# A change to a kernel

A Trainium2 kernel in raw Bass. Each change is traced through the code before it is run; then its result is given, and at the end why.

## The inputs

From the reference program:

~~~python
D_MODEL = 1024
BATCH = 1
SEQ = 1024
DEPTH = 2
N_MIXERS = 2
GRID_W = 64
N_MEM = 256
MEM_HEADS = 4
MEM_DH = 64
MEM_W = MEM_HEADS * MEM_DH
NA_HEADS = 12
NA_DH = 64
NA_W = NA_HEADS * NA_DH
WIN_H_MAX = 8
WIN_W = 16
ML_HEADS = 4
ML_DH = 192
ML_W = ML_HEADS * ML_DH
CONV_K = 5
CHUNK = 128
MIX_W = NA_W + MEM_W
N_EXPERTS = 16
N_GROUPS = 4
EXPERTS_PER_GROUP = N_EXPERTS // N_GROUPS
TOP_K = 2
D_EXPERT = 512
MOE_BLOCK = 128
ALPHA = (2 * DEPTH) ** 0.25
BETA = (8 * DEPTH) ** -0.25
LN_EPS = 1e-5
PLE_DIM = 256
MIX_WIDTH = D_MODEL
N_EVEN = (DEPTH + 1) // 2
N_ODD = DEPTH // 2
DEEPNORM_ALPHA = (2.0 * DEPTH) ** 0.25
DEEPNORM_BETA = (8.0 * DEPTH) ** -0.25
RMS_EPS = 1e-6
DN_HEADS = 4
DN_DK = 128
DN_DV = 128
DN_WIDTH = DN_HEADS * DN_DV
DN_QKV = 2 * DN_HEADS * DN_DK + DN_WIDTH
DN_AB = 4 * DN_HEADS
DN_CONV = 5
DN_CHUNK = 64
RK_HEADS = 8
RK_HEAD = 64
RK_WIDTH = RK_HEADS * RK_HEAD
RK_DECAY_LORA = 64
RK_ICLR_LORA = 64
RK_GN_EPS = 64e-5
HY_WIDTH = MIX_WIDTH
HY_EMB = 33
def setup_inputs(seed=0):
    out = dict(first_inputs(seed))
    for name, value in second_inputs(seed + 1).items():
        if name != "x":
            out[name + "_2"] = value
    return out
def setup_inputs(seed=0):
    import zlib
    import numpy as np
    out = dict(_drawn_inputs(seed))
    spreads = {}
    factors = {'mem_ln_g': 4.582,
     'mem_ln_b': 4.002,
     'na_rpb': 4.897,
     'ml_conv_b': 2.885,
     'ml_norm_g': 2.966,
     'ml_skip': 5.053,
     'dn_a_log_2': 2.898,
     'dn_norm_2': 64.0,
     'rk_w2_2': 40.085,
     'rk_a0_2': 8.0,
     'rk_a2_2': 3.065,
     'rk_k_k_2': 64.0,
     'rk_k_a_2': 57.161,
     'rk_r_k_2': 3.724,
     'rk_ln_w_2': 64.0,
     'rk_ln_b_2': 64.0,
     'hy_conv_b_2': 8.0,
     'hy_ffn_w1_2': 4.371,
     'hy_ffn_b1_2': 8.0,
     'hy_ffn_w2_2': 4.643,
     'hy_ffn_b2_2': 8.0,
     'hy_ffn_w3_2': 4.418,
     'hy_ffn_b3_2': 8.0,
     'hy_ffn_freq_2': 8.0,
     'hy_ffn_out_2': 4.542,
     'hy_deltas_2': 8.0,
     'ple_norm_2': 4.457,
     'ln_g_2': 4.137,
     'ln_b_2': 4.024}
    for name, (base, spread) in spreads.items():
        noise = np.random.default_rng([zlib.crc32(name.encode()), seed]).standard_normal(out[name].shape)
        drawn = base * np.exp(spread * noise) if base else spread * noise
        out[name] = jnp.asarray(drawn.astype(out[name].dtype))
    for name, factor in factors.items():
        out[name] = (out[name] * factor).astype(out[name].dtype)
    return out
~~~

## The kernel

This version passes the check below. Parts that the changes do not touch are left out, as marked.

~~~python
from contextlib import ExitStack, contextmanager
import numpy as np
import concourse.bass as bass
from concourse import mybir
ALU = mybir.AluOpType
ACT = mybir.ActivationFunctionType
F32 = mybir.dt.float32
I32 = mybir.dt.int32
AX = mybir.AxisListType.X
P = 128
BANK = 512
POOL_SEMS = []
# ... lines 13 to 19 left out
    def sb(self, name, shape, dt=F32):
        return self.ctx.enter_context(self.nc.sbuf_tensor(f"{self.name}_{name}", shape, dt))
# ... lines 22 to 44 left out
def product(nc, name, rhs, w, out, tile=P, unroll=2):
    K, F = w.shape
    N = rhs.shape[2]
# ... lines 48 to 61 left out
        stored = [s.pool_sem(f"stored{b}") for b in bufs]
# ... lines 63 to 106 left out
        self.rhs, self.tiles = rhs, tiles
# ... lines 108 to 111 left out
        self.products, self.kept = s.sem("products"), s.sem("kept")
# ... lines 113 to 145 left out
def project_tm(nc, name, xT, w, out, cblock):
    D, F = w.shape
    T = xT.shape[2]
    KD, NT, NB = D // P, T // P, F // cblock
# ... lines 150 to 155 left out
        w_loaded, products, copied, stored, turns = (s.sem(n) for n in ("w_loaded", "products", "copied", "stored", "turns"))
# ... lines 157 to 187 left out
def memory_keys(nc, mem, g, b, w_kv, ident, mem_kT_out, mem_v_out):
    M, D = mem.shape
    W2 = w_kv.shape[1]
    MT, KD, W = M // P, D // P, W2 // 2
# ... lines 192 to 205 left out
        m_loaded, w_loaded, chain, variances, roots, normed, turned, mT_ready, keys, values, kept, stored = (
            s.sem(n) for n in ("m_loaded", "w_loaded", "chain", "variances", "roots", "normed", "turned", "mT_ready", "keys",
                               "values", "kept", "stored"))
# ... lines 209 to 262 left out
def memory_attention(nc, name, q_rows, mem_kT_in, mem_v_in, ident, out_rows):
    T = q_rows.shape[1]
    DH = 64
    M = mem_kT_in.shape[2]
    SCALE = float(DH) ** -0.5
    steps = [(i, j) for i in range(T // P) for j in range(2)]
    N = len(steps)
# ... lines 270 to 281 left out
        q_loaded, scores, maxima, exps, probs, turned, probs_T, outs, kept, chain, stored = (
            s.sem(n) for n in ("q_loaded", "scores", "maxima", "exps", "probs", "turned", "probs_T", "outs", "kept", "chain", "stored"))
# ... lines 284 to 359 left out
def neighbourhood_attention(nc, hT, v_tm, bias, mask, ident, out_rows):
    T = hT.shape[1]
    DH, GW, WH = 64, 64, 8
    R = T // GW
    W = v_tm.shape[1]
    PAIRS = W // P
# ... lines 366 to 374 left out
    with Stage(nc, "na") as s:
# ... lines 376 to 390 left out
        mask_loaded, biased, scores, maxima, exps, probs, turned, probs_T, outs, kept, chain, stored, passed = (
            s.sem(n) for n in ("mask_loaded", "biased", "scores", "maxima", "exps", "probs", "turned", "probs_T",
                               "outs", "kept", "chain", "stored", "passed"))
        CH = 1 + 3 * R
# ... lines 395 to 509 left out
def project_and_norm(nc, name, mixedT, w, x_tm, alpha, xT, ident, g, b):
    D, F = w.shape
# ... lines 512 to 524 left out
        gb_loaded, products, added, variances, roots, normed, turned, kept, chain = (
            s.sem(n) for n in ("gb_loaded", "products", "added", "variances", "roots", "normed", "turned", "kept", "chain"))
# ... lines 527 to 590 left out
def add_and_norm(nc, name, x_rows, x_tm, place, y_rows, alpha, xT, ident, g, b):
    NT, D = x_tm.shape[1], x_tm.shape[2]
# ... lines 593 to 604 left out
        gb_loaded, used, variances, roots, scales, centred, normed, turned, kept, chain = (
            s.sem(n) for n in ("gb_loaded", "used", "variances", "roots", "scales", "centred", "normed", "turned", "kept", "chain"))
# ... lines 607 to 681 left out
SLOTS = 64
# ... lines 683 to 685 left out
def route(nc, name, xT, x_tm, router_w, router_b, tri, x_rows, tables):
    expert, fresh, place, token, weight = tables
    NT, T = x_tm.shape[1], xT.shape[2]
    KD, E = xT.shape[1], router_w.shape[1]
    G, GS = 4, E // 4
    BIG = 1e30
    NB = expert.shape[1]
    NL = NB // 2
    with Stage(nc, name) as s:
        rw = s.sb("rw", [P, KD, E])
        rb = s.sb("rb", [P, E])
# ... lines 697 to 705 left out
        one = s.sb("one", [P, NT])
# ... lines 707 to 713 left out
        passed = s.sb("passed", [P, NB, E])
# ... lines 715 to 860 left out
def expert_blocks(nc, name, tables, w_gate, w_up, w_down, ident, x_rows, y_rows):
    expert, fresh, place, token, weight = tables
    E, KD, F = w_gate.shape[0], w_gate.shape[1] // P, w_gate.shape[2]
    KF, D = w_down.shape[1] // P, w_down.shape[2]
    NB = expert.shape[1]
# ... lines 866 to 869 left out
    with Stage(nc, name + "e") as s:
# ... lines 871 to 902 left out
        with s.block() as block:
# ... lines 904 to 941 left out
            def _(pe):
                half = [slice(l * SLOTS, (l + 1) * SLOTS) for l in lanes]
# ... lines 944 to 1186 left out
def mlstm_scan(nc, qT, kT, kx, vx, ab, ident, masks, h_out):
# ... lines 1188 to 1190 left out
    U = 2 * HEADS
# ... lines 1192 to 1196 left out
    units = [(d, h) for d in range(2) for h in range(HEADS)]
    with Stage(nc, "ms") as s:
# ... lines 1199 to 1204 left out
        at = s.sb("at", [P, 3, U])
        am = s.sb("am", [P, U, P])
        wt = s.sb("wt", [P, U, P])
        M = s.sb("M", [P, U])
# ... lines 1209 to 1222 left out
        with s.block() as block:
# ... lines 1224 to 1284 left out
            def _(dve):
# ... lines 1286 to 1291 left out
                CH = 25
                with dve.Fori(0, NC) as t:
# ... lines 1294 to 1305 left out
                    for d in range(2):
                        r = slice(d * HEADS, (d + 1) * HEADS)
                        link(dve.tensor_tensor(wt[:, r, :], mk[:, 2 + d:3 + d, :].to_broadcast([P, HEADS, P]), xp[:, r, :], ALU.subtract))
                        last = P - 1 if d == 0 else 0
# ... lines 1310 to 1350 left out
def head_norm_gate(nc, name, h_sum, heads, eps, g, gate_rows, out_rows, ident, ctile, rms, skip=None, xc_rows=None,
# ... lines 1352 to 1357 left out
    with Stage(nc, name) as s:
# ... lines 1359 to 1375 left out
        with s.block() as block:
# ... lines 1377 to 1412 left out
            def _(dve):
# ... lines 1414 to 1416 left out
                for n in range(NT):
                    dve.wait_ge(b_loaded, 16 * n + 16)
                    dve.tensor_tensor(a[:, n, :], a[:, n, :], b[:, n % 2, :], ALU.add).then_inc(summed, 1)
                    dve.wait_ge(summed, n + 1)
# ... lines 1421 to 1468 left out
CK = 64
EXP_HALF = float(np.exp(-0.5))
class UnitInverse:
    PE, ACTS, DVES = 8, 6, 7
    def __init__(self, s, name, G, blk, eye, banks):
        self.G, self.blk, self.eye = G, blk, eye
# ... lines 1475 to 1478 left out
        self.products, self.by_act, self.by_dve, self.passed = (s.sem(f"{name}{n}") for n in ("products", "by_act", "by_dve", "passed"))
    def wide(self, x):
        return x.rearrange("p (a s) -> p a s", a=1).to_broadcast([P, self.G, CK])
    def tensor(self, pe, t, level):
# ... lines 1483 to 1495 left out
        if acts:
            pe.wait_ge(self.by_act, t * self.ACTS + acts)
        pe.wait_ge(self.by_dve, t * self.DVES + dves)
        pe.sem_inc(self.passed, 1)
        if level == 1:
            prod(self.pa, self.DT, self.D)
            last = prod(self.pb, self.D, self.DT)
        elif level == 2:
            prod(self.pa, self.D2T, self.D2)
            prod(self.pb, self.D2, self.D2T)
            last = prod(self.pc, self.D2, self.R)
        elif level == 3:
            prod(self.pa, self.D4T, self.D4)
            last = prod(self.pc, self.D4, self.R)
        elif level == 4:
            last = prod(self.pc, self.D8, self.R)
        elif level == 5:
            turn(self.pa, self.R)
            prod(self.pb, self.R, self.N)
            last = prod(self.pc, self.N, self.R)
        elif level == 6:
            last = prod(self.pa, self.MT, self.M)
        elif level == 7:
            last = prod(self.pc, self.M2, self.Z)
        else:
            last = prod(self.pa, self.Q, self.Z)
        last.then_inc(self.products, 1)
    def scalar(self, act, t, level):
        pairs = {1: ((self.D2, self.pa),), 2: ((self.D4, self.pa), (self.D4T, self.pb)), 3: ((self.D8, self.pa),),
                 5: ((self.M, self.pb), (self.Q, self.pa)), 6: ((self.M2, self.pa),), 8: ((self.inv_T, self.pa),)}[level]
        act.wait_ge(self.products, t * self.PE + level)
        for out, x in pairs:
            c = act.activation(out[:], x, ACT.Copy)
        c.then_inc(self.by_act, 1)
    def vector_start(self, dve, link):
# ... lines 1531 to 1533 left out
        dve.tensor_tensor(self.R[:], self.wide(self.eye[:]), self.DT[:], ALU.subtract).then_inc(self.by_dve, 1)
    def vector(self, dve, t, level, link):
        dve.wait_ge(self.products, t * self.PE + level)
        if level == 1:
            dve.tensor_copy(self.D2T[:], self.pb).then_inc(self.by_dve, 1)
        elif level <= 4:
            dve.wait_ge(self.by_dve, t * self.DVES + level)
            dve.tensor_tensor(self.R[:], self.R[:], self.pc, ALU.add).then_inc(self.by_dve, 1)
        elif level == 5:
            link(dve.tensor_copy(self.MT[:], self.pc))
            dve.tensor_tensor(self.Z[:], self.wide(self.eye[:]), self.MT[:], ALU.subtract).then_inc(self.by_dve, 1)
# ... lines 1545 to 1547 left out
def delta_inputs(nc, xT, w_qkv, w_gate, gate_rows, conv_w, ab, dt_bias, a_log, consts, ident, kqT_out, kx_out, vx_out, gt, etot):
    T = xT.shape[2]
    NT = T // P
    columns = lambda w: list(w.rearrange("(k p) (i f) -> i p k f", p=P, f=P)[i] for i in range(w.shape[1] // P))
    tiles = columns(w_qkv) + columns(w_gate)
    N, NI = len(tiles), w_qkv.shape[1] // P
# ... lines 1554 to 1558 left out
    with Stage(nc, "di") as s:
# ... lines 1560 to 1577 left out
        stored = [s.sem(f"stored{b}") for b in range(3)]
# ... lines 1579 to 1585 left out
        with s.block() as block:
# ... lines 1587 to 1648 left out
            def _(act):
# ... lines 1650 to 1660 left out
                for i in range(N + 2):
# ... lines 1662 to 1674 left out
                    if j in turning:
# ... lines 1676 to 1679 left out
                        act.activation(to[:, n % 2], tp[:], ACT.Copy).then_inc(turned_used, 1)
# ... lines 1681 to 1688 left out
            def _(dve):
# ... lines 1690 to 1709 left out
                dve.tensor_tensor(gt[:, :, 3, :], gv[1], gt[:, :, 0, :], ALU.subtract).then_inc(g4, 1)
# ... lines 1711 to 1735 left out
def rwkv_inputs(nc, xT, w_in, w_gate, gate_rows, mu, w0, a0, k_k, k_a, r_k, w2, a2, consts, resets, f_out, vT_out, bonus_out, pcs):
    W = vT_out.shape[0]
    T = xT.shape[2]
    PAIRS = W // P
    LR = w2.shape[1]
# ... lines 1741 to 1746 left out
    N = GATE + PAIRS
    tiles = [w_v[:, :, 3 * W:3 * W + 2 * LR], w_v[:, :, 3 * W + 2 * LR:3 * W + 3 * LR]]
    tiles += [w_v[:, :, i * W + p * P:i * W + (p + 1) * P] for p in range(PAIRS) for i in range(3)]
    tiles += [gate_v[:, :, p * P:(p + 1) * P] for p in range(PAIRS)]
    with Stage(nc, "ri") as s:
# ... lines 1752 to 1773 left out
        rows = Products(s, xT, tiles)
# ... lines 1775 to 1779 left out
        stored, v_stored, bonus_stored = (s.pool_sem(n) for n in ("stored", "v_stored", "bonus_stored"))
        with s.block() as block:
            @block.sync
            def _(sp):
                rows.load(sp, 0)
                sp.dma_start(m[:, 0:2, :], mu).then_inc(par_loaded, 16)
                for i, ap in enumerate((w0[0], w0[1], a0, k_k, k_a, r_k)):
                    sp.dma_start(par[:, i, :], ap).then_inc(par_loaded, 16)
                rows.load(sp, 1)
                for out_, ap in ((w2s[0:LR, 0, :], w2[0]), (w2s[LR:2 * LR, 0, :], w2[1]), (w2s[0:LR, 1, :], a2)):
# ... lines 1790 to 1846 left out
            def _(act):
                act.wait_ge(padded, 2)
                for n in range(N):
# ... lines 1850 to 1855 left out
                    rows.keep(act, n, x[0:tiles[n].shape[2], n % 3, 1:T + 1])
# ... lines 1857 to 1884 left out
            def _(dve):
# ... lines 1886 to 1893 left out
                def shift(n, out_, tile):
                    r = slice(0, tiles[n].shape[2])
# ... lines 1896 to 1907 left out
                for p in range(PAIRS):
# ... lines 1909 to 1918 left out
                    link(dve.tensor_scalar(k2[:], aap, 1.0, col(4), ALU.subtract, ALU.mult))
# ... lines 1920 to 1922 left out
                    dve.tensor_tensor(sgp[:, 0, :], cum[:, 0, :], sgp[:, 0, :], ALU.subtract).then_inc(cums, 1)
# ... lines 1924 to 1929 left out
                    link(dve.tensor_tensor(after, wide, after, ALU.subtract))
# ... lines 1931 to 1947 left out
def two_scans(nc, qkT, kx, vx, gt, etot, dn_masks, o_out, f, vT, pcs, rk_masks, y_out, eye, blk):
# ... lines 1949 to 1951 left out
    W = vT.shape[0]
    PAIRS = W // P
    U = 2 * PAIRS
    qk_v = qkT.rearrange("(k h p) (n t) -> n p k h t", p=P, h=HEADS, t=CK)
    v_v = vT.rearrange("(i p) (n t) -> n p i t", p=P, t=CK)
    A, B, K, R = range(4)
    with Stage(nc, "sc") as s:
# ... lines 1959 to 1965 left out
        at = s.sb("at", [P, 4, HEADS])
# ... lines 1967 to 1970 left out
        bank = [s.ps(f"p{i}", [P, HEADS * DK]) for i in range(4)]
        narrow = [b[:, 0:HEADS * CK].rearrange("p (h t) -> p h t", h=HEADS) for b in bank[0:3]]
        rows = [b[:].rearrange("p (h c) -> p h c", h=HEADS) for b in bank]
        inv = UnitInverse(s, "inv", HEADS, blk, eye, narrow)
        grp = narrow[0]
        kkp = bank[1][:].rearrange("p (a h t) -> p a h t", a=2, h=HEADS)
        q_out, o_out_ps, wp, s_out = rows[1], rows[2], rows[3], [rows[1], rows[0]]
        rx = [s.sb(f"rx{c}", [P, 2, 4, PAIRS, CK]) for c in range(2)]
        rv = [s.sb(f"rv{c}", [P, 2, PAIRS, CK]) for c in range(2)]
        rmk = s.sb("rmk", [P, 3, U, CK])
        pc = s.sb("pc", [P, 2, PAIRS])
        rak, rrb, rrk, rbt, rkt, rvt, rz, ru, ry, rstate = (
            s.sb(n, [P, U, CK]) for n in ("rak", "rrb", "rrk", "rbt", "rkt", "rvt", "rz", "ru", "ry", "rstate"))
        rb = [s.ps(f"r{i}", [P, U, CK]) for i in range(4)]
        rinv = UnitInverse(s, "rinv", U, blk, eye, [rb[0][:], rb[1][:], rb[2][:]])
        loaded = [s.sem(f"loaded{c}") for c in range(2)]
        r_loaded = [s.sem(f"r_loaded{c}") for c in range(2)]
        names = ("ready", "mask_loaded", "chain", "cur", "g_rows", "decays", "exps", "kks", "turned", "ks", "L_ready", "e2_ready",
                 "z_ready", "news", "new_ready", "outs1", "o1_used", "outs2", "o_ready", "stored", "states", "s_ready", "turns")
        (ready, mask_loaded, chain, cur, g_rows, decays, exps, kks, turned, ks, L_ready, e2_ready, z_ready, news, new_ready,
         outs1, o1_used, outs2, o_ready, stored, states, s_ready, turns) = (s.sem(n) for n in names)
        (r_pairs, r_masked, r_turned, r_kept, r_zs, r_z_ready, r_us, r_u_ready, r_states, r_s_ready, r_ys, r_y_ready, r_stored) = (
            s.sem(f"r_{n}") for n in (
                "pairs", "masked", "turned", "kept", "zs", "z_ready", "us", "u_ready", "states", "s_ready", "ys", "y_ready", "stored"))
        half = [slice(0, CK), slice(CK, P)]
        units = [(d, p) for d in range(2) for p in range(PAIRS)]
        with s.block() as block:
            @block.sync
            def _(sp):
                sp.dma_start(mk[:], dn_masks).then_inc(mask_loaded, 16)
                sp.dma_start(rmk[:], rk_masks).then_inc(mask_loaded, 16)
                def load(c, chunk):
                    for d in range(2):
# ... lines 2004 to 2008 left out
                        sp.dma_start(rv[c][:, d], v_v[n]).then_inc(r_loaded[c], 16)
                        sp.dma_start(kts[c][half[d]], kx.rearrange("(n t) (h c) -> n t h c", t=CK, c=DK)[n]).then_inc(loaded[c], 16)
                        sp.dma_start(vs[c][half[d]], vx.rearrange("(n t) (h c) -> n t h c", t=CK, c=DK)[n]).then_inc(loaded[c], 16)
                def store(chunk):
                    for d in range(2):
                        sp.dma_start(o_out[d].rearrange("(n t) (h c) -> n t h c", t=CK, c=DK)[chunk[d]], o[half[d]]).then_inc(stored, 16)
                def store_y(chunk):
                    for d in range(2):
                        for h in range(2):
                            sp.dma_start(y_out[d].rearrange("(n t) (q h e) -> n t h q e", t=CK, h=2, e=CK)[chunk[d], :, h],
                                         ry[half[h], d * PAIRS:(d + 1) * PAIRS, :]).then_inc(r_stored, 16)
                def turn(t, c, chunk, coming):
                    if coming:
                        sp.wait_ge(r_ys, t)
                        sp.sem_inc(turns, 1)
                        sp.wait_ge(s_ready, t * 2)
                        sp.wait_ge(states, t)
                        sp.sem_inc(turns, 1)
                        load(1 - c, coming)
                    sp.wait_ge(r_y_ready, t + 1)
                    sp.sem_inc(turns, 1)
                    store_y(chunk)
                    sp.wait_ge(o_ready, t + 1)
                    sp.sem_inc(turns, 1)
# ... lines 2033 to 2038 left out
                for c in range(2):
                    t = NC - 2 + c
                    turn(t, c, [t, NC - 1 - t], [t + 1, NC - 2 - t] if c == 0 else None)
                sp.wait_ge(stored, 32 * NC)
# ... lines 2043 to 2105 stand in the diff
                    pe.sem_inc(inv.passed, 1)
                    for h in range(HEADS):
                        for r in half:
                            mm = pe.matmul(grp[r, h, :], at[r, 0, h:h + 1].to_broadcast([CK, CK]), eye[r, :], start=True, stop=True)
                    mm.then_inc(g_rows, 1)
                def keys(t, c, pair):
                    x = xs[c]
                    pe.wait_ge(loaded[c], pair * 128 + 128)
                    for h in range(HEADS):
                        for d, r in enumerate(half):
# ... lines 2116 to 2118 left out
                def keys_of_state(t, c):
                    for h in range(HEADS):
                        for d, r in enumerate(half):
                            mm = pe.matmul(wp[r, h, :], xs[c][:, d, 1, h, :], state[:, d, h, :], start=True, stop=True)
                    mm.then_inc(ks, 1)
                def turn_L(t):
                    pe.wait_ge(L_ready, t + 1)
                    pe.wait_ge(o_ready, t)
                    pe.sem_inc(inv.passed, 1)
                    for h in range(HEADS):
                        for r in half:
                            mm = pe.matmul(inv.pc[r, h, :], inv.L[r, h, :], eye[r, :], start=True, stop=True)
                    mm.then_inc(turned, 1)
                def queries(t, c):
                    pe.wait_ge(inv.by_act, t * inv.ACTS + 4)
                    for h in range(HEADS):
                        for d, r in enumerate(half):
                            mm = pe.matmul(q_out[r, h, :], xs[c][:, d, 0, h, :], state[:, d, h, :], start=True, stop=True)
                    mm.then_inc(outs1, 1)
                def new(t):
                    pe.wait_ge(z_ready, t + 1)
                    pe.wait_ge(inv.by_act, t * inv.ACTS + inv.ACTS)
                    pe.sem_inc(inv.passed, 1)
                    for h in range(HEADS):
                        for r in half:
                            mm = pe.matmul(wp[r, h, :], inv.inv_T[r, h, :], z[r, h, :], start=True, stop=True)
                    mm.then_inc(news, 1)
                def end(t, c):
                    pe.wait_ge(new_ready, t + 1)
                    pe.wait_ge(o1_used, t + 1)
                    pe.sem_inc(inv.passed, 1)
                    for d in range(2):
                        for h in range(HEADS):
                            mm = pe.matmul(s_out[d][:, h, :], kts[c][half[d], h, :], vn[half[d], h, :], start=True, stop=True)
                    mm.then_inc(states, 1)
                    for h in range(HEADS):
                        for r in half:
                            mm = pe.matmul(o_out_ps[r, h, :], e2[r, h, :], vn[r, h, :], start=True, stop=True)
                    mm.then_inc(outs2, 1)
                pe.wait_ge(ready, 1)
                with pe.Fori(0, NC // 2) as pair:
                    for c in range(2):
# ... lines 2161 to 2164 left out
                        keys_of_state(t, c)
                        r_more(t, c)
                        turn_L(t)
                        r_level_1(t)
                        inv.tensor(pe, t, 1)
                        for level in range(2, 9):
                            rinv.tensor(pe, t, level)
                            inv.tensor(pe, t, level)
                            if level == 4:
                                r_z(t, c)
                            if level == 6:
                                queries(t, c)
                            if level == 7:
                                r_y_of_state(t, c)
                        r_u(t)
                        new(t)
                        r_end(t)
                        end(t, c)
            @block.scalar
            def _(act):
                with act.Fori(0, NC // 2) as pair:
                    for c in range(2):
                        t = pair * 2 + c
# ... lines 2188 to 2196 stand in the diff
                        act.wait_ge(r_us, t + 1)
                        act.activation(ru[:], rb[1][:], ACT.Copy).then_inc(r_u_ready, 1)
                        act.wait_ge(news, t + 1)
                        act.activation(vn[:], wp, ACT.Copy).then_inc(new_ready, 1)
                        act.wait_ge(r_ys, t + 1)
                        act.wait_ge(r_stored, t * 64)
                        act.activation(ry[:], rb[3][:], ACT.Copy).then_inc(r_y_ready, 1)
            @block.vector
            def _(dve):
                def cols(k, n=CK):
                    return at[:, k, :].rearrange("p (h a) -> p h a", a=1).to_broadcast([P, HEADS, n])
                def now(t, link):
                    for d, r in enumerate(half):
                        n = t if d == 0 else (NC - 1) - t
                        dve.tensor_copy(at[r], gt[r, n]).then_inc(cur, 1)
# ... lines 2212 to 2216 left out
                def decay(t, link):
                    dve.wait_ge(g_rows, t + 1)
                    link(dve.tensor_tensor(e1[:], inv.wide(mk[:, 0, :]), grp, ALU.subtract))
                    link(dve.tensor_tensor(e2[:], inv.wide(mk[:, 1, :]), grp, ALU.add))
                    dve.tensor_tensor(e1[:], e1[:], cols(0), ALU.add).then_inc(decays, 1)
                    dve.tensor_tensor(e2[:], e2[:], cols(0), ALU.subtract).then_inc(decays, 1)
# ... lines 2223 to 2238 stand in the diff
                    link(dve.tensor_tensor(inv.L[:], e1[:], kkp[:, 0], ALU.mult))
                    dve.tensor_tensor(inv.L[:], inv.L[:], cols(2), ALU.mult).then_inc(L_ready, 1)
                    dve.tensor_tensor(e2[:], e2[:], kkp[:, 1], ALU.mult).then_inc(e2_ready, 1)
                def start(t, link):
                    dve.wait_ge(turned, t + 1)
                    dve.wait_ge(L_ready, t + 1)
                    link(dve.tensor_copy(inv.LT[:], inv.pc))
                    inv.vector_start(dve, link)
                def rest(t, c, link):
                    dve.wait_ge(ks, t + 1)
                    link(dve.tensor_tensor(z[:], wp, cols(1, DK), ALU.mult))
                    link(dve.tensor_tensor(z[:], vs[c][:], z[:], ALU.subtract))
                    dve.tensor_tensor(z[:], z[:], cols(2, DK), ALU.mult).then_inc(z_ready, 1)
                def out_of_state(t, link):
                    dve.wait_ge(outs1, t + 1)
                    dve.wait_ge(stored, t * 32)
                    dve.tensor_tensor(o[:], q_out, cols(1, DK), ALU.mult).then_inc(o1_used, 1)
                    for d in range(2):
                        link(dve.tensor_tensor(state[:, d], state[:, d], et[:, d].rearrange("p (h a) -> p h a", a=1).to_broadcast([P, HEADS, DK]),
                                               ALU.mult))
                def r_minus(t):
                    dve.wait_ge(r_zs, t + 1)
                    dve.tensor_scalar(rz[:], rb[3][:], -1.0, None, ALU.mult).then_inc(r_z_ready, 1)
                def r_state(t, link):
                    dve.wait_ge(r_states, t + 1)
                    link(dve.tensor_tensor(rstate[:], rstate[:], rb[2][:], ALU.add))
                    dve.tensor_tensor(rstate[:], rstate[:], pc[:].rearrange("p d (q a) -> p (d q) a", a=1).to_broadcast([P, U, CK]),
                                      ALU.mult).then_inc(r_s_ready, 1)
                def end(t):
                    dve.wait_ge(states, t + 1)
                    for d in range(2):
                        dve.tensor_tensor(state[:, d], state[:, d], s_out[d], ALU.add).then_inc(s_ready, 1)
                    dve.wait_ge(outs2, t + 1)
                    dve.wait_ge(o1_used, t + 1)
                    dve.tensor_tensor(o[:], o[:], o_out_ps, ALU.add).then_inc(o_ready, 1)
                first = Chain(dve, chain)
                first(dve.memset(state[:], 0.0))
                first(dve.memset(rstate[:], 0.0))
                first(dve.memset(o[:], 0.0))
                dve.wait_ge(mask_loaded, 32)
                dve.memset(z[:], 0.0).then_inc(ready, 1)
                dve.wait_ge(ready, 1)
                CH = 20
                with dve.Fori(0, NC // 2) as pair:
                    for c in range(2):
                        t = pair * 2 + c
                        link = Chain(dve, chain, t * CH + 3)
                        now(t, link)
                        r_lower(t)
                        decay(t, link)
# ... lines 2289 to 2292 left out
                        for level in (1, 2, 3, 4, 5, 7):
                            rinv.vector(dve, t, level, link)
                            inv.vector(dve, t, level, link)
                            if level == 1:
                                rest(t, c, link)
                            if level == 2:
                                link(dve.tensor_tensor(kts[c][:], kts[c][:], cols(3, DK), ALU.mult))
                            if level == 4:
                                r_minus(t)
                        out_of_state(t, link)
                        r_state(t, link)
                        end(t)
                        dve.wait_ge(s_ready, t * 2 + 2)
                        dve.wait_ge(r_s_ready, t + 1)
                        assert link.n == CH, link.n
def hyena_inputs(nc, xT, w, gate_rows, conv_w, conv_b, ident, out):
    T = xT.shape[2]
    NG = gate_rows.shape[0] // P
    N = w.shape[1] // P
# ... lines 2312 to 2315 left out
    with Stage(nc, "hi") as s:
# ... lines 2317 to 2324 left out
        stored = [s.pool_sem(f"stored{b}") for b in range(2)]
        g_stored = [s.sem(f"g_stored{b}") for b in range(2)]
        cw_loaded, padded, chain, conv, turned, kept = (s.sem(n) for n in ("cw_loaded", "padded", "chain", "conv", "turned", "t_kept"))
        with s.block() as block:
# ... lines 2329 to 2354 left out
            def _(act):
                act.wait_ge(padded, 4)
                for i in range(N):
# ... lines 2358 to 2365 left out
                    if 0 <= j < NI:
# ... lines 2367 to 2369 left out
                        act.activation(to[j % 2][:], tp[j % 2][:], ACT.Copy).then_inc(kept, 1)
# ... lines 2371 to 2396 left out
def hyena_spectra(nc, featsT, times, not_first, w1, w2, w3, vecs, w_out, deltas, skip, dft_rows, dft_groups, dft_edge,
                  rows, spectra, edges):
    T = featsT.shape[1]
    E, FW = w1.shape
    N2 = T // P
    CB = BANK
    ORDER, D = 2, w_out.shape[1] // 4
    GROUPS = dft_groups.shape[1]
    PAIRS = GROUPS // 2
# ... lines 2406 to 2415 left out
    with Stage(nc, "hf") as s:
# ... lines 2417 to 2441 left out
        (loaded, consts_loaded, zeroed, consts, chain, layers, sines, reduced, absd, wins, raw, made, absv, summed, row_sums, evicted, norms, normed, units,
         spectra_made) = (s.sem(n) for n in (
             "loaded", "consts_loaded", "zeroed", "consts", "chain", "layers", "sines", "reduced", "absd", "wins", "raw", "made", "absv", "summed", "row_sums",
             "evicted", "norms", "normed", "units", "spectra_made"))
# ... lines 2446 to 2448 left out
        stored = [s.sem(f"stored{c}") for c in range(2)]
# ... lines 2450 to 2453 left out
        with s.block() as block:
            @block.sync
            def _(sp):
                sp.wait_ge(zeroed, 1)
                for b, r in enumerate((slice(0, FW), slice(FW, P))):
# ... lines 2459 to 2478 left out
                def load_pair(q, pr):
                    i = q * PAIRS + pr
                    if i >= 4:
                        before = i - 4
                        sp.wait_ge(units, before // PAIRS * UNITS + before % PAIRS + 2)
# ... lines 2484 to 2506 left out
            def _(pe):
# ... lines 2508 to 2536 left out
                def norm(q):
                    pe.wait_ge(summed, (q + 1) * (N2 - 1))
# ... lines 2539 to 2542 left out
                def second_step(q, u):
# ... lines 2544 to 2552 left out
                    mm.then_inc(units, 1)
# ... lines 2554 to 2568 left out
            def _(act):
                def sine_layers():
                    for i in range(6):
                        half = slice(i % 2 * BANK, (i % 2 + 1) * BANK)
                        act.wait_ge(reduced, i + 1)
                        act.activation(hd[:, half], rd[:, half], ACT.Sin).then_inc(sines, 1)
# ... lines 2575 to 2580 left out
                def magnitudes(q, n):
# ... lines 2582 to 2586 left out
                    else:
                        act.wait_ge(summed, q * (N2 - 1) + max(n - 2, 0))
                        act.activation(aw[:, n % 2], fb[:, i % 2], ACT.Abs).then_inc(absv, 1)
                def keep(q, n):
                    for r in range(2):
# ... lines 2592 to 2594 left out
                        act.activation(ro[:, k % 4, :], rp[:, r, :], ACT.Copy).then_inc(evicted, 1)
# ... lines 2596 to 2613 left out
            def _(pool):
                for q in range(len(JOBS)):
                    for n in range(1, N2):
                        k = q * (N2 - 1) + n
                        pool.wait_ge(absv, q * N2 + n + 1)
                        pool.wait_ge(summed, k - 1)
                        pool.tensor_tensor(ab[:, q % 2], ab[:, q % 2], aw[:, n % 2], ALU.add).then_inc(summed, 1)
            @block.vector
            def _(dve):
# ... lines 2623 to 2626 left out
                for i in range(6):
                    half = slice(i % 2 * BANK, (i % 2 + 1) * BANK)
# ... lines 2629 to 2650 left out
                def make_spectra(q, u):
# ... lines 2652 to 2655 left out
                    dve.wait_ge(units, w + 1)
# ... lines 2657 to 2676 left out
def hyena_convolve(nc, xv, dft_rows, dft_groups, idft_groups, idft_rows, spectra, edges, rows, back, z):
# ... lines 2678 to 2681 left out
    PAIRS = GROUPS // 2
# ... lines 2683 to 2689 left out
    with Stage(nc, "hc") as s:
# ... lines 2691 to 2707 left out
        (consts, row_sums, rows_kept, units, products, y_re, y_im, turned, turned_kept, results, done) = (s.sem(n) for n in (
# ... lines 2709 to 2720 left out
        for k, use in enumerate(uses):
# ... lines 2722 to 2731 left out
        with s.block() as block:
# ... lines 2733 to 2779 left out
            def _(pe):
# ... lines 2781 to 2792 left out
                def middle(q):
                    for pr in range(PAIRS + 2):
                        if pr < PAIRS:
# ... lines 2796 to 2803 left out
                            mm.then_inc(units, 1)
# ... lines 2805 to 2814 left out
                def last(q):
# ... lines 2816 to 2831 left out
            def _(act):
                def first(q):
                    for n in range(N2):
                        for r in range(2):
# ... lines 2836 to 2838 left out
                            act.activation(ro[:, k % 4, :], rp[:, ring[("first", q, n, r)] % 2, :], ACT.Copy).then_inc(rows_kept, 1)
                            act.wait_ge(rows_kept, k + 1)
                            act.dma_start(rows_out[q % HALVES, n, r], ro[:, k % 4, :]).then_inc(rows_stored[k % 4], 16)
                def middle(q):
                    for pr in range(PAIRS):
                        i = q * PAIRS + pr
                        act.wait_ge(turned, i + 1)
                        for gi in range(2):
                            k = 2 * i + gi
                            act.wait_ge(back_stored[k % 4], 16 * (k // 4))
                            act.activation(co[:, k % 4, :], cp[:, gi, :], ACT.Copy).then_inc(turned_kept, 1)
# ... lines 2850 to 2857 left out
            def _(pool):
                for i in range(len(JOBS) * PAIRS):
# ... lines 2860 to 2862 left out
                    pool.tensor_tensor(y[:, c, 0, :], t1[:, c, 0, :], t1[:, c, 1, :], ALU.subtract).then_inc(y_re, 1)
            @block.vector
            def _(dve):
                def middle(q):
                    for pr in range(PAIRS):
                        i = q * PAIRS + pr
                        c, b = i % 2, i % 4
                        dve.wait_ge(units, i + 1)
# ... lines 2871 to 2881 left out
                def last(q):
# ... lines 2883 to 2886 left out
                        dve.tensor_tensor(z[:, n, h * CB:(h + 1) * CB], rp[:, ring[("last", q, n, 0)] % 2, :], xx[:, h, n, :],
                                          ALU.mult).then_inc(done, 1)
# ... lines 2889 to 2893 left out
def gate_and_turn(nc, name, z, gate_rows, out_rows, ident):
    NT, D = z.shape[1], z.shape[2]
# ... lines 2896 to 2901 left out
        stored = [s.pool_sem(f"stored{c}") for c in range(2)]
        gated, turned, done = (s.sem(n) for n in ("gated", "turned", "done"))
# ... lines 2904 to 2941 left out
def layer_embedding(nc, name, xT, x_tm, pT, ple_w, ple_norm, ple_gate, ident):
    K2, T = pT.shape
    D = ple_gate.shape[0]
# ... lines 2945 to 2957 left out
        loaded, g_loaded, chain, es, kept, squares, roots, gates, sigs, added, consts = (s.sem(n) for n in (
            "loaded", "g_loaded", "chain", "es", "kept", "squares", "roots", "gates", "sigs", "added", "consts"))
        turned, turned_kept = s.sem("turned"), s.sem("turned_kept")
# ... lines 2961 to 3040 left out
DN_W, DN_HEADS, RK_W, RK_PAIRS, RK_LORA = 512, 4, 512, 4, 64
ALPHA = 4.0 ** 0.25
def build_program(nc, I, out):
# ... lines 3044 to 3048 left out
    with ExitStack() as kept:
        def sb(name, *shape):
            return kept.enter_context(nc.sbuf_tensor(name, list(shape), F32))
# ... lines 3052 to 3058 left out
        NB = expert_blocks_at_most(SEQ, N_EXPERTS)
# ... lines 3060 to 3142 left out
def constants():
# ... lines 3144 to 3154 left out
    add = lambda seen: np.where(seen, 0, -1e30).astype(f32)
# ... lines 3156 to 3159 left out
    both = lambda a, b: np.concatenate([a, b]).astype(f32)
    c["dn_masks"] = np.stack([both(add(below), add(above)), both(add(upto), add(frm))], 1)
    sums = np.zeros((P, 4, P), f32)
# ... lines 3163 to 3166 left out
    units = lambda f, b: np.stack([both(f, f)] * RK_PAIRS + [both(b, b)] * RK_PAIRS, 1)
# ... lines 3168 to 3257 left out
def kernel(**inputs):
# ... lines 3259 to 3268 left out
    result = run_bass_kernel_spmd(nc, [arrays], core_ids=[0])
    return result.results[0]["out"].reshape(1, SEQ, D_MODEL)
~~~

## The check

Each version is built for the chip and then run in the instruction-level simulator with its race detector on. The run must end, and the outputs must be finite and agree with the reference within bounds. A version can fail by a data race, a semaphore race, a deadlock, NaN or inf, wrong values, a read of memory that it has not written, or a refusal by the build. The simulator fills memory that was never written with NaN and refuses most reads of bytes that still belong to an earlier tile.

## Change 1, to the kernel above

~~~diff
--- before.py
+++ after.py
@@ -2043,63 +2043,69 @@
                 sp.wait_ge(r_stored, 64 * NC)
             @block.tensor
             def _(pe):
-                def tiles(out, a, b, first=True, last=True):
-                    for u in range(U):
-                        for r in half:
-                            mm = pe.matmul(out[r, u, :], a(u)[r], b(u)[r], start=first and (last or u == 0), stop=last, skip_group_check=True)
-                    return mm
                 def S(q):
                     return lambda u: q[:, u, :]
                 def X(c, k):
                     return lambda u: rx[c][:, units[u][0], k, units[u][1], :]
-                def turned_tiles(out, a):
+                def eyes(u):
+                    return eye[:]
+                def straight(out, a, b, u, **flags):
+                    for r in half:
+                        mm = pe.matmul(out[r, u, :], a(u)[r], b(u)[r], skip_group_check=True, **flags)
+                    return mm
+                def crossed(out, a, b, u, **flags):
+                    for r, other in zip(half, half[::-1]):
+                        mm = pe.matmul(out[other, u, :], a(u)[r], b(u)[r], skip_group_check=True, **flags)
+                    return mm
+                def both(out, a, b, out2, a2, b2):
                     for u in range(U):
-                        for r in half:
-                            mm = pe.matmul(out[r, u, :], a(u)[r], eye[r, :], start=True, stop=True)
+                        straight(out, a, b, u, start=True, stop=True)
+                        mm = crossed(out2, a2, b2, u, start=True, stop=True)
+                    return mm
+                def summed(out, a, b, a2, b2, started=False):
+                    for u in range(U):
+                        straight(out, a, b, u, start=(u == 0 and not started), stop=False)
+                        mm = crossed(out, a2, b2, (u + U // 2) % U, start=False, stop=(u >= U // 2))
                     return mm
                 def r_products(t, c, pair):
                     pe.wait_ge(r_loaded[c], pair * 64 + 64)
                     pe.wait_ge(r_u_ready, t)
                     pe.sem_inc(rinv.passed, 1)
-                    tiles(rb[0], X(c, A), X(c, B))
-                    tiles(rb[1], X(c, B), X(c, A)).then_inc(r_pairs, 1)
                     pe.wait_ge(r_s_ready, t)
                     pe.sem_inc(rinv.passed, 1)
-                    tiles(rb[2], X(c, K), X(c, A))
+                    both(rb[0], X(c, A), X(c, B), rb[2], X(c, K), X(c, A)).then_inc(r_pairs, 1)
                     pe.wait_ge(r_y_ready, t)
                     pe.sem_inc(rinv.passed, 1)
-                    tiles(rb[3], X(c, B), X(c, R)).then_inc(r_pairs, 1)
+                    both(rb[1], X(c, B), X(c, A), rb[3], X(c, K), X(c, R)).then_inc(r_pairs, 1)
                 def r_more(t, c):
                     pe.wait_ge(r_masked, t * 5 + 2)
                     pe.sem_inc(rinv.passed, 1)
-                    tiles(rb[0], X(c, K), X(c, R)).then_inc(r_pairs, 1)
-                    turned_tiles(rb[1], X(c, B)).then_inc(r_turned, 1)
+                    both(rb[0], X(c, B), X(c, R), rb[2], X(c, K), eyes).then_inc(r_pairs, 1)
                     pe.wait_ge(r_masked, t * 5 + 4)
                     pe.sem_inc(rinv.passed, 1)
-                    turned_tiles(rb[2], X(c, K)).then_inc(r_turned, 1)
-                    turned_tiles(rb[3], lambda u: rv[c][:, units[u][0], units[u][1], :]).then_inc(r_turned, 1)
+                    both(rb[1], X(c, B), eyes, rb[3], lambda u: rv[c][:, units[u][0], units[u][1], :], eyes).then_inc(r_turned, 1)
                 def r_level_1(t):
                     pe.wait_ge(r_masked, t * 5 + 5)
                     pe.wait_ge(r_kept, t * 3 + 3)
                     rinv.tensor(pe, t, 1)
                 def r_z(t, c):
-                    tiles(rb[3], X(c, A), S(rstate), last=False)
-                    tiles(rb[3], S(rak), S(rvt), first=False).then_inc(r_zs, 1)
+                    summed(rb[3], X(c, A), S(rstate), S(rak), S(rvt)).then_inc(r_zs, 1)
                 def r_y_of_state(t, c):
                     pe.wait_ge(r_z_ready, t + 1)
                     pe.sem_inc(rinv.passed, 1)
-                    tiles(rb[3], X(c, R), S(rstate), last=False)
+                    for u in range(U):
+                        straight(rb[3], X(c, R), S(rstate), u, start=(u == 0), stop=False)
                 def r_u(t):
                     pe.wait_ge(rinv.by_act, t * rinv.ACTS + rinv.ACTS)
                     pe.sem_inc(rinv.passed, 1)
-                    tiles(rb[1], S(rinv.inv_T), S(rz)).then_inc(r_us, 1)
+                    for u in range(U):
+                        mm = straight(rb[1], S(rinv.inv_T), S(rz), u, start=True, stop=True)
+                    mm.then_inc(r_us, 1)
                 def r_end(t):
                     pe.wait_ge(r_u_ready, t + 1)
                     pe.sem_inc(rinv.passed, 1)
-                    tiles(rb[2], S(rbt), S(ru), last=False)
-                    tiles(rb[2], S(rkt), S(rvt), first=False).then_inc(r_states, 1)
-                    tiles(rb[3], S(rrb), S(ru), first=False, last=False)
-                    tiles(rb[3], S(rrk), S(rvt), first=False).then_inc(r_ys, 1)
+                    summed(rb[2], S(rbt), S(ru), S(rkt), S(rvt)).then_inc(r_states, 1)
+                    summed(rb[3], S(rrb), S(ru), S(rrk), S(rvt), started=True).then_inc(r_ys, 1)
                 def g_of_rows(t):
                     pe.wait_ge(cur, t * 4 + 4)
                     pe.wait_ge(s_ready, t * 2)
@@ -2188,9 +2194,11 @@
                         act.wait_ge(decays, t * 2 + 2)
                         act.activation(e1[:], e1[:], ACT.Exp).then_inc(exps, 1)
                         act.activation(e2[:], e2[:], ACT.Exp).then_inc(exps, 1)
-                        for i, kept in enumerate((rbt, rkt, rvt)):
-                            act.wait_ge(r_turned, t * 3 + i + 1)
-                            act.activation(kept[:], rb[1 + i][:], ACT.Copy).then_inc(r_kept, 1)
+                        act.wait_ge(r_pairs, t * 3 + 3)
+                        act.activation(rkt[:], rb[2][:], ACT.Copy).then_inc(r_kept, 1)
+                        act.wait_ge(r_turned, t + 1)
+                        act.activation(rbt[:], rb[1][:], ACT.Copy).then_inc(r_kept, 1)
+                        act.activation(rvt[:], rb[3][:], ACT.Copy).then_inc(r_kept, 1)
                         for level in (1, 2, 3, 5, 6, 8):
                             rinv.scalar(act, t, level)
                             inv.scalar(act, t, level)
@@ -2223,16 +2231,16 @@
                 def r_lower(t):
                     dve.wait_ge(r_pairs, t * 3 + 1)
                     dve.tensor_tensor(rinv.L[:], rmk[:, 0], rb[0][:], ALU.mult).then_inc(r_masked, 1)
-                    dve.tensor_tensor(rinv.LT[:], rmk[:, 1], rb[1][:], ALU.mult).then_inc(r_masked, 1)
+                    dve.tensor_tensor(rak[:], rmk[:, 1], rb[2][:], ALU.mult).then_inc(r_masked, 1)
                 def r_mask(t):
                     dve.wait_ge(r_pairs, t * 3 + 2)
-                    dve.tensor_tensor(rak[:], rmk[:, 1], rb[2][:], ALU.mult).then_inc(r_masked, 1)
-                    dve.tensor_tensor(rrb[:], rmk[:, 2], rb[3][:], ALU.mult).then_inc(r_masked, 1)
+                    dve.tensor_tensor(rinv.LT[:], rmk[:, 1], rb[1][:], ALU.mult).then_inc(r_masked, 1)
+                    dve.tensor_tensor(rrk[:], rmk[:, 2], rb[3][:], ALU.mult).then_inc(r_masked, 1)
                 def r_start(t, link):
-                    dve.wait_ge(r_masked, t * 5 + 2)
+                    dve.wait_ge(r_masked, t * 5 + 4)
                     rinv.vector_start(dve, link)
                     dve.wait_ge(r_pairs, t * 3 + 3)
-                    dve.tensor_tensor(rrk[:], rmk[:, 2], rb[0][:], ALU.mult).then_inc(r_masked, 1)
+                    dve.tensor_tensor(rrb[:], rmk[:, 2], rb[0][:], ALU.mult).then_inc(r_masked, 1)
                 def lower(t, link):
                     dve.wait_ge(exps, t * 2 + 2)
                     dve.wait_ge(kks, t + 1)
~~~

### Trace

1. The hunks, in order.
- TensorE helpers: `tiles` and `turned_tiles` go. `straight`, `crossed`, `both`, `summed` and `eyes` come. `crossed` reads operands on half `r` and writes PSUM on half `other`.
- `r_products`: rb[0] gets A·B straight with rb[2] K·A crossed, then rb[1] gets B·A straight with rb[3] K·R crossed. `r_pairs` +1 each.
- `r_more`: rb[0] gets B·R straight with rb[2] K turned crossed (`r_pairs`), then rb[1] gets B turned straight with rb[3] v turned crossed (`r_turned`, now once a trip).
- `r_z` and `r_end`: `summed` into rb[3] and rb[2]. `r_y_of_state` and `r_u`: straight only.
- ScalarE: the copies into rkt, rbt, rvt get new waits.
- VectorE: the five masked products are reordered, and `r_start` waits for `t*5+4`.

2. Shapes. W = 512, PAIRS = 4, U = 8. Each `rb[i]` is [128, 8, 64] fp32, 2048 bytes a partition, which is one bank. `half` is partitions 0–63 and 64–127. Every matmul is 64×64×64. The operand start partition picks the row tile and the output start partition picks the column tile. `eyes(u)[r]` is `eye[r, :]` as before. A crossed matmul has both operands on one start partition and its output at 0 or 64. The Trainium skill, "TensorE: Matmul & The Clock Gate", takes row and column position separately from those starts, so the form is legal.

3. Values. Write h for the head on half h.
- rak, rkt, rvt and rrk all come from `crossed`, so head h sits on half 1−h in each.
- In `summed`, `crossed(out, rak, rvt)` reads half r (head 1−r) and writes half `other` = 1−r, the straight place of that head. The same holds for rkt·rvt and rrk·rvt.
- Masks: `both(f, f)` and `both(b, b)` are equal on the two halves, so rmk is indifferent to the swap.
- rinv.L, rinv.LT, rrb and rbt stay straight and meet straight ru, rz and rstate.
The algebra matches the old code.

4. Accumulation bits in `r_z`.
- u=0: straight writes unit 0, half 0 with start (clears bits on quadrants 0–1), then half 1 with start (clears quadrants 2–3). Crossed then writes unit 4 without start onto cleared bits, so it overwrites.
- u=1..3: the same without start, on units 1–3 and 5–7.
- u=4: straight adds onto unit 4 and crossed adds onto unit 0.
- u=7: units 7 and 3.
Every unit gets one overwrite and one add. In `r_end`, `started=True` adds both terms onto the R·state sum that `r_y_of_state` left in rb[3]. No printed matmul starts a group in rb[3] between them. `stop` falls on units 0–3 only, and the flag has no effect on the bits. The sums come out right.

5. Counts per trip. `r_pairs` 3, `r_masked` 5, `r_kept` 3, `r_turned` 1. At t=0 VectorE waits for `r_pairs` 1, 2, 3 and ScalarE for `r_pairs` 3 and `r_turned` 1. At t=15 (NC = 1024/64 = 16) the values are 46, 47, 48 and 16. All are reached. Cycle test: `r_more` needs `r_masked` t*5+2 from `r_lower` and t*5+4 from `r_mask`, whose own waits are only for `r_products`. `r_products` now waits for `r_s_ready >= t` first, produced in trip t−1 after `r_end`, which precedes it on TensorE. The call order in lines 2161–2164 and 2289–2292 is left out; the printed waits form no cycle.

6. Cross-engine bank use at the start of a trip.
- First `both` writes rb[0] and rb[2]. rb[2] was last read by `r_state`, covered by `r_s_ready >= t`. rb[0] was last read by rinv level 8 on ScalarE, which `r_u` waited for.
- Second `both` writes rb[1] and rb[3] while VectorE reads rb[0] and rb[2], so the banks differ. rb[1] is covered by `r_u_ready`, rb[3] by `r_y_ready`.
- `r_more` first writes rb[0] and rb[2] after `r_masked >= t*5+2`, which counts exactly those two readers.
- It then writes rb[1] and rb[3] after t*5+4. Meanwhile ScalarE reads rb[2] and VectorE reads rb[0]. No two engines share a bank.
- `r_level_1` waits for `r_masked` t*5+5 and `r_kept` t*3+3 before it reuses any of them.

7. SBUF writers against old readers.
- rak is now written after `r_pairs >= t*3+1`; its reader `r_z(t−1)` is an earlier matmul, and matmuls complete in program order.
- rrk, rrb, rkt, rvt and rbt were read by `r_end(t−1)`, also before that increment.
- rinv.L is at count t*5+1 and rinv.LT at t*5+3, so `wait_ge(r_masked, t * 5 + 4)` covers both before `vector_start`.
- `r_z` reads rak and rvt after the `r_level_1` waits.
Every first read has a writer.

8. Row tiles in `both`. Per u the four matmuls are (row 0, out, half 0), (row 1, out, half 1), (row 0, out2, half 1), (row 1, out2, half 0). `out` and `out2` are different banks in all four calls. Each bank × quadrant is written from one row tile only.

9. Row tiles in `summed`. Does the same separation hold when both calls write `out`? `r_z` at t=0, u=0:
- straight: row tile 0 to rb[3] partitions 0–63, unit 0; row tile 1 to rb[3] partitions 64–127, unit 0;
- crossed: row tile 0 to rb[3] partitions 64–127, unit 4; row tile 1 to rb[3] partitions 0–63, unit 4.
The second and third matmuls are adjacent, come from different row tiles, and write quadrants 2–3 of one bank. The first and fourth share quadrants 0–1, and the fourth is followed by u=1's row tile 0 write to the same quadrants. No wait, semaphore or drain stands between them. The `(u + U // 2) % U` offset separates only columns. The Trainium skill, "PSUM — Partial Sum Buffer", states that different row tiles cannot use one bank at once, that software must synchronise them, and that two such writes into one bank × quadrant raised the collision error at four or more columns; here there are 64. It also states that a different address in the same bank × quadrant still collides. In-order start and end of matmuls does not remove the overlap, since matmuls on different row tiles run concurrently. In the old `tiles` each row tile wrote only its own quadrants. This is a PSUM bank conflict in every trip.

10. `r_end` repeats the pattern on rb[2] and again on rb[3], later in the same trip than `r_z`.

11. Weighing. Operands, values, counts and cross-engine order close in steps 2–8. The fault in step 9 is fixed by program text and is met first in `r_z` at t=0, after level 4. It stands on every schedule. The forecast is a PSUM bank conflict between TensorE row tiles, reported as a data race.

Verdict before the run: it fails with a data race (chance of passing: 22 in 100).

### Result

The version failed with a data race.

~~~text
PsumBankConflict: PSUM bank conflict (core 0): PE WRITE(sc_r3) and the earlier PE WRITE(sc_r3) both use PSUM bank 7, partitions 64-95, and nothing orders them: the earlier instruction is PE instruction #7985 and engine PE is only synchronized with PE instructions through #7959. PSUM collision: two Tensor Engine matmuls from different row tiles (stationary operands at SBUF partitions 64 and 0, tiling mode 64x64) write the same PSUM bank quadrant (partitions 64-127 and 64-127) without ordering. The PE array runs different row tiles of one tiling mode concurrently; on trn2 this is NRT error 1004 (PSUM_COLLISION) at 4 or more fp32 columns per matmul and silently wrong sums at 1-2 columns.
Prior Instruction I-13554 :  PE Matmult out=[dt.float32@sc_r3_set+32768:[[512, 64], [1, 64]]] in=[dt.float32@sc_rstate_set+32768:[[512, 64], [1, 64]], dt.float32@sc_rx0_set+131072:[[2048, 64], [1, 64]]] start_tensor_calc=True stop_tensor_calc=False tile_size=(64, 64) tile_position=(64, 64) 
Current Instruction I-13555 :  PE Matmult out=[dt.float32@sc_r3_set+33024:[[512, 64], [1, 64]]] in=[dt.float32@sc_rvt_set+256:[[512, 64], [1, 64]], dt.float32@sc_rak_set+256:[[512, 64], [1, 64]]] start_tensor_calc=False stop_tensor_calc=False tile_size=(64, 64) tile_position=(0, 64) 
~~~

## Trying a fix

Steps 9 and 10 already found this. In the message, prior I-13554 is `straight` of rstate, row tile 64; current I-13555 is `crossed` of rak and rvt, row tile 0. Both write sc_r3, bank 7, partitions 64-127. The repair orders the row-tile change in `r_z` and `r_end`.

~~~diff
--- before.py
+++ after.py
@@ -1995,4 +1995,5 @@
         half = [slice(0, CK), slice(CK, P)]
         units = [(d, p) for d in range(2) for p in range(PAIRS)]
+        r_firsts = s.sem("r_firsts")
         with s.block() as block:
             @block.sync
@@ -2063,9 +2064,4 @@
                         mm = crossed(out2, a2, b2, u, start=True, stop=True)
                     return mm
-                def summed(out, a, b, a2, b2, started=False):
-                    for u in range(U):
-                        straight(out, a, b, u, start=(u == 0 and not started), stop=False)
-                        mm = crossed(out, a2, b2, (u + U // 2) % U, start=False, stop=(u >= U // 2))
-                    return mm
                 def r_products(t, c, pair):
                     pe.wait_ge(r_loaded[c], pair * 64 + 64)
@@ -2090,5 +2086,12 @@
                     rinv.tensor(pe, t, 1)
                 def r_z(t, c):
-                    summed(rb[3], X(c, A), S(rstate), S(rak), S(rvt)).then_inc(r_zs, 1)
+                    for u in range(U):
+                        mm = straight(rb[3], X(c, A), S(rstate), u, start=(u == 0), stop=False)
+                    mm.then_inc(r_firsts, 1)
+                    pe.wait_ge(r_firsts, t * 2 + 1)
+                    pe.sem_inc(rinv.passed, 1)
+                    for u in range(U):
+                        mm = crossed(rb[3], S(rak), S(rvt), u, start=False, stop=True)
+                    mm.then_inc(r_zs, 1)
                 def r_y_of_state(t, c):
                     pe.wait_ge(r_z_ready, t + 1)
@@ -2105,6 +2108,15 @@
                     pe.wait_ge(r_u_ready, t + 1)
                     pe.sem_inc(rinv.passed, 1)
-                    summed(rb[2], S(rbt), S(ru), S(rkt), S(rvt)).then_inc(r_states, 1)
-                    summed(rb[3], S(rrb), S(ru), S(rrk), S(rvt), started=True).then_inc(r_ys, 1)
+                    for u in range(U):
+                        straight(rb[2], S(rbt), S(ru), u, start=(u == 0), stop=False)
+                        mm = crossed(rb[3], S(rrk), S(rvt), u, start=False, stop=False)
+                    mm.then_inc(r_firsts, 1)
+                    pe.wait_ge(r_firsts, t * 2 + 2)
+                    pe.sem_inc(rinv.passed, 1)
+                    for u in range(U):
+                        y_mm = straight(rb[3], S(rrb), S(ru), u, start=False, stop=True)
+                        mm = crossed(rb[2], S(rkt), S(rvt), u, start=False, stop=True)
+                    y_mm.then_inc(r_ys, 1)
+                    mm.then_inc(r_states, 1)
                 def g_of_rows(t):
                     pe.wait_ge(cur, t * 4 + 4)
~~~

Each bank now gets one row-tile mapping between waits. `r_end` keeps straight and crossed paired on different banks. Its first crossed write to rb[3] follows `r_y_of_state` through `r_us` and `r_u_ready`. `r_firsts` rises twice a trip, so its waits are t*2+1 and t*2+2. The bits still give one overwrite and then adds. The risk is a second fault hidden in later, partly left-out lines, or one more semaphore; both look small. Chance of passing: 86 in 100.

The patched version passed the check.

The run confirms that the patched version has no reported conflict and that its outputs agree, though it was not run on a chip. The patch cures the fault. `r_z` gives up alternating straight and crossed matmuls; `r_end` keeps both kinds side by side on different banks, with one wait between its two passes. The hunks for `r_z` and `r_end` were not run apart, so the run does not show separately that `r_end` needs its wait. No other printed pair needs mending.

## Why change 1 failed

The Trainium skill, "PSUM — Partial Sum Buffer", gives the rule: matmuls from different row tiles of one tiling mode must not write one bank × quadrant without ordering. In the original kernel `tiles` wrote `out[r, u, :]` from operands on the same `r`, so each quadrant had one row tile, and queue order was enough. A chip would be harmed: each matmul writes 64 fp32 columns, and the skill page measured error 1004 at four or more (this kernel not run on a chip).

The trace in hindsight. Step 9 decided it, and step 10 named the second place, which the first run did not reach and the patch also mends.

The message shows a crossed matmul built at `tile_position=(0, 64)`, which bears out step 2's claim that the form is legal. The patched version's pass agrees with step 3 on operands and swapped heads, and with step 5 that the counts are reached and no cycle forms, although step 5 rested on left-out call order and on an unprinted definition of `NC`. Step 4's unit offset was not tested: `summed` is gone from the patched version, where in `r_z` the straight pass overwrites each unit and the crossed pass adds to it.

To carry over. When a change alters which row tile of a row-tiled matmul writes which PSUM partitions, list for each PSUM bank × quadrant the row tiles that write it. Two row tiles of one tiling mode there need a wait or an explicit drain between them, or separate banks or quadrants; a column offset inside the bank does not separate them.
